# A change to a kernel

A Trainium2 kernel in Tile. Each change is traced through the code before it is run; then its result is given, and at the end why.

## The inputs

From the reference program:

~~~python
D_MODEL = 1024
BATCH = 1
SEQ = 1024
DEPTH = 1
DEC_BATCH = 8
DEC_SEQ = 16
PAST_LEN = 1024
CHUNK = 64
HEAD_DIM = 64
N_HEADS = D_MODEL // HEAD_DIM
N_HEADS_SB = N_HEADS // 2
N_HEADS_CB = N_HEADS - N_HEADS_SB
W_SB = N_HEADS_SB * HEAD_DIM
W_CB = N_HEADS_CB * HEAD_DIM
MIX_WIDTH = W_SB + W_CB
BAND_CHUNKS = 8
BAND = BAND_CHUNKS * CHUNK
REL_MAX = 128
D_FF = -(-8 * D_MODEL // (3 * 256)) * 256
PLE_DIM = 256
QBLOCK = 128
EPS = 1e-6
kernel_name = "hymba_stickbreak_chunkband_stream_step"
_drawn_inputs = setup_inputs
def setup_inputs(seed: int = 0) -> dict:
    key = jax.random.key(seed)
    ks = jax.random.split(key, 24)
    n = jax.random.normal
    f = jnp.float32
    lb = min(BAND, PAST_LEN)
    return {
        "x_prompt": n(ks[0], (BATCH, SEQ, D_MODEL), f),
        "x_sample": n(ks[1], (DEC_BATCH, DEC_SEQ, D_MODEL), f),
        "p_prompt": n(ks[2], (DEPTH, BATCH, SEQ, PLE_DIM), f),
        "p_sample": n(ks[3], (DEPTH, DEC_BATCH, DEC_SEQ, PLE_DIM), f),
        "cache_sb_k": n(ks[4], (DEPTH, DEC_BATCH, PAST_LEN, N_HEADS_SB, HEAD_DIM), f),
        "cache_sb_v": n(ks[5], (DEPTH, DEC_BATCH, PAST_LEN, N_HEADS_SB, HEAD_DIM), f),
        "cache_cb_k": n(ks[6], (DEPTH, DEC_BATCH, lb, N_HEADS_CB, HEAD_DIM), f),
        "cache_cb_v": n(ks[7], (DEPTH, DEC_BATCH, lb, N_HEADS_CB, HEAD_DIM), f),
        "g_mix": 1.0 + 0.05 * n(ks[8], (DEPTH, D_MODEL), f),
        "w_in": n(ks[9], (DEPTH, D_MODEL, 3 * MIX_WIDTH), f) * D_MODEL ** -0.5,
        "rel_table": 0.5 * n(ks[10], (DEPTH, 2 * REL_MAX + 1, N_HEADS_CB), f),
        "g_out_sb": 1.0 + 0.05 * n(ks[11], (DEPTH, W_SB), f),
        "g_out_cb": 1.0 + 0.05 * n(ks[12], (DEPTH, W_CB), f),
        "w_out": n(ks[13], (DEPTH, MIX_WIDTH, D_MODEL), f) * MIX_WIDTH ** -0.5,
        "g_ffn": 1.0 + 0.05 * n(ks[14], (DEPTH, D_MODEL), f),
        "w_gate": n(ks[15], (DEPTH, D_MODEL, D_FF), f) * D_MODEL ** -0.5,
        "w_up": n(ks[16], (DEPTH, D_MODEL, D_FF), f) * D_MODEL ** -0.5,
        "w_down": n(ks[17], (DEPTH, D_FF, D_MODEL), f) * D_FF ** -0.5,
        "g_ple": 1.0 + 0.05 * n(ks[18], (DEPTH, D_MODEL), f),
        "w_ple_gate": n(ks[19], (DEPTH, D_MODEL, D_MODEL), f) * D_MODEL ** -0.5,
        "w_ple_proj": n(ks[20], (DEPTH, PLE_DIM, D_MODEL), f) * PLE_DIM ** -0.5,
        "g_final": 1.0 + 0.05 * n(ks[21], (D_MODEL,), f),
    }
def setup_inputs(seed=0):
    import zlib
    import numpy as np
    out = dict(_drawn_inputs(seed))
    spreads = {}
    factors = {'g_ple': 21.545}
    for name, (base, spread) in spreads.items():
        noise = np.random.default_rng([zlib.crc32(name.encode()), seed]).standard_normal(out[name].shape)
        drawn = base * np.exp(spread * noise) if base else spread * noise
        out[name] = __import__('jax').numpy.asarray(drawn.astype(out[name].dtype))
    for name, factor in factors.items():
        out[name] = (out[name] * factor).astype(out[name].dtype)
    return out
~~~

## The kernel

This version passes the check below. Parts that the changes do not touch are left out, as marked.

~~~python
from contextlib import ExitStack
from itertools import zip_longest
import numpy as np
import concourse.bacc as _bacc
import concourse.bass as bass
import concourse.tile as tile
from concourse import mybir
from concourse._compat import with_exitstack
from concourse.bass_utils import run_bass_kernel_spmd as _run
from concourse.masks import make_identity
F32 = mybir.dt.float32
F32R = mybir.dt.float32r
BF16 = mybir.dt.bfloat16
AF = mybir.ActivationFunctionType
ALU = mybir.AluOpType
AX = mybir.AxisListType
PSUM = bass.MemoryType.PSUM
DRAM = bass.MemoryType.DRAM
P = 128
D = 1024
KT = 8
NP = 8
NT = 9
HD = 64
DFF = 2816
EPS = 1e-6
NEG = -1e30
LATE = 3
OB, TB = 1, 1
def interleave(main, side, ratio):
    due = 0.0
    for _ in main:
        due += ratio
        while due >= 1.0:
            due -= 1.0
            if next(side, "end") == "end":
                due = float("-inf")
    for _ in side:
        pass
@with_exitstack
def tile_hymba_step(
# ... lines 42 to 52 left out
    w_in: bass.AP,
    rel: bass.AP,
    rel_new: bass.AP,
    g_out_sb: bass.AP,
# ... lines 57 to 77 left out
):
    nc = tc.nc
    V, A, G, T = nc.vector, nc.scalar, nc.gpsimd, nc.tensor
    cst = ctx.enter_context(tc.tile_pool(name="cst", bufs=1))
    dram = ctx.enter_context(tc.tile_pool(name="dram", bufs=1, space=DRAM))
    ident = cst.tile([P, P], F32, name="ident")
    make_identity(nc, ident)
    identb = cst.tile([P, P], BF16, name="identb")
    V.tensor_copy(identb, ident)
    maskb = cst.tile([P, P], BF16, name="maskb")
    G.memset(maskb, 0.0)
    G.affine_select(out=maskb, in_=maskb, pattern=[[-1, P]], compare_op=ALU.is_ge, fill=NEG, base=-1,
                    channel_multiplier=1)
    nhalf = cst.tile([P, 16], F32, name="nhalf")
    V.memset(nhalf, -0.5)
    g_out = cst.tile([P, KT], F32, name="g_out")
    zero = cst.tile([P, P], F32, name="zero")
# ... lines 95 to 100 left out
    def mm3(out, ah, al, bh, bl, start, stop):
        T.matmul(out, lhsT=ah, rhs=bh, start=start, stop=False)
        T.matmul(out, lhsT=ah, rhs=bl, start=False, stop=False)
        T.matmul(out, lhsT=al, rhs=bh, start=False, stop=stop)
    def sub(eng, out, a, hi):
        eng.tensor_tensor(out, a, hi.bitcast(F32), op=ALU.subtract)
    def rstd_of(pool, ss, n, scale, tag):
        r = pool.tile([P, n], F32, name="r_" + tag, tag="r_" + tag)
        V.tensor_scalar(r[:, :n], ss, scale, EPS, op0=ALU.mult, op1=ALU.add)
        G.tensor_tensor(r[:, :n], r[:, :n], nhalf[:, :n], op=ALU.pow)
        return r
    def load_row(pool, src, tag):
        t_ = pool.tile([P, D], F32, name="row_" + tag, tag=tag)
        nc.sync.dma_start(t_, src.broadcast_to([P, D]))
        return t_
    class Chunks:
        def __init__(self, pool, pre, width, raws, pairs):
            self.pool, self.pre, self.width, self.raws, self.pairs = pool, pre, width, raws, pairs
        def raw(self, src, k, n):
            r = self.pool.tile([P, self.width], F32, name=self.pre + "raw", tag=self.pre + "raw", bufs=self.raws)
            v = r[:, : k * n].rearrange("p (k n) -> p k n", k=k)
            nc.sync.dma_start(v, src)
            return v
        def pair(self, k, n):
            out = []
            for part in ("hi", "lo"):
                t_ = self.pool.tile([P, self.width], F32R, name=self.pre + part, tag=self.pre + part, bufs=self.pairs)
                out.append(t_[:, : k * n].rearrange("p (k n) -> p k n", k=k))
            return out
        def parts(self, v, k, n, cuts, eng=None):
            h, l = self.pair(k, n)
            s = k // cuts
            for i in range(cuts):
                o = slice(i * s, (i + 1) * s)
                A.copy(h[:, o], v[:, o])
                sub(eng or G, l[:, o], v[:, o], h[:, o])
            return h, l
        def load(self, src, k, n, cuts=2):
            return self.parts(self.raw(src, k, n), k, n, cuts)
    def cols(w, c, n=256):
        return w[:, c * n : (c + 1) * n].rearrange("(k p) c -> p k c", p=P)
    class Transposed:
        def __init__(self):
            self.t = [[[None, None] for g in range(3)] for n in "hl"]
        def add(self, pool, half, name):
            for n in range(2):
                for g in range(3):
                    self.t[n][g][half] = pool.tile([P, KT // 2, 384], F32R, name=f"{name}{'hl'[n]}{g}{half}")
        def rows(self, g, k):
            return [self.t[n][g][k // 4][:, k % 4] for n in range(2)]
        def tok(self, t, k):
            g, o = divmod(t, 3)
            return [v[:, o * P : (o + 1) * P] for v in self.rows(g, k)]
        def dst(self, t, half):
            g, o = divmod(t, 3)
            return [self.t[n][g][half][:, :, o * P : (o + 1) * P] for n in range(2)]
    def transposed(pst, h, hT, t):
        for half in range(2):
            dh, dl = hT.dst(t, half)
            pt = pst.tile([P, 512], F32, name="pt", tag="T")
            for j in range(4):
                c = (half * 4 + j) * P
                T.transpose(pt[:, j * P : (j + 1) * P], h[:, c : c + P], ident)
            pv = pt.rearrange("p (k n) -> p k n", k=4)
            A.copy(dh, pv)
            sub(V, dl, pv, dh)
    def normed(pool, x, g_row, t, bufs=2):
        h = pool.tile([P, D], F32, name="hrow", tag="hrow", bufs=bufs)
        ss = pool.tile([P, 1], F32, name="ss", tag="ss")
        A.activation(h, x, AF.Square, accum_out=ss)
        r = rstd_of(pool, ss, 1, 1.0 / D, "n")
        V.scalar_tensor_tensor(h, x, r[:, 0:1], g_row, op0=ALU.mult, op1=ALU.mult)
        return h
    qkT = [[[dram.tile([4, P, NT * P], F32, name=f"{nm}T{g}{n}") for n in "hl"] for nm in "qk"] for g in range(2)]
    vhl = [dram.tile([2, NT * P, 512], F32, name=f"v{g}") for g in range(2)]
    mixp = [dram.tile([NP * P, P], F32, name=f"mixp{i}") for i in range(8)]
    proj = dram.tile([NT * P, D], F32, name="proj")
    mixs = [dram.tile([8 * P, HD], F32, name=f"mixs{i}") for i in range(2)]
    kv_prompt = {(0, 1): sb_k_p, (0, 2): sb_v_p, (1, 1): cb_k_p, (1, 2): cb_v_p}
    kv_sample = {(0, 1): sb_k_s, (0, 2): sb_v_s, (1, 1): cb_k_s, (1, 2): cb_v_s}
    def qkv_group(grp, ch, hT, stg, pso, pst):
        def parts(n, src, scale=1.0):
            hl = [stg.tile([P, 384], F32R, name=f"st{x}", tag=f"st{x}")[:, :n] for x in "hl"]
            if scale == 1.0:
                A.copy(hl[0], src)
                sub(V, hl[1], src, hl[0])
            else:
                A.activation(hl[0], src, AF.Copy, scale=scale)
                V.scalar_tensor_tensor(hl[1], src, scale, hl[0].bitcast(F32), op0=ALU.mult, op1=ALU.subtract)
            return [x.bitcast(F32) for x in hl]
        def transposed_out(w, c, g, hl):
            for x in range(2):
                nc.sync.dma_start(qkT[grp][w][x][c, :, g * 384 : (g + 1) * 384], hl[x])
        order = [(w, c) for w in (1, 2, 0) for c in range(2)]
        for i, (w, c) in enumerate(order):
                if i == 0:
                    nxt = ch.load(cols(w_in[0], (grp * 3 + w) * 2 + c), KT, 256, 4)
                wh, wl = nxt
                if i + 1 < len(order):
                    w2, c2 = order[i + 1]
                    nxt = ch.load(cols(w_in[0], (grp * 3 + w2) * 2 + c2), KT, 256, 2)
                if w == 0:
                    for pr in range(2):
                        m = slice(pr * P, (pr + 1) * P)
                        for g in range(3):
                            ps = pso.tile([P, 384], F32, name="ps", tag="O")
                            for k in range(KT):
                                mm3(ps, wh[:, k, m], wl[:, k, m], *hT.rows(g, k), k == 0, k == KT - 1)
                            transposed_out(0, c * 2 + pr, g, parts(384, ps, HD**-0.5))
                            yield
                    continue
                for g in range(3):
                    st = stg.tile([P, 3, 256], F32, name="st", tag="st", bufs=2)
                    for o in range(3):
                        ps = pso.tile([P, 256], F32, name="ps", tag="O")
                        for k in range(KT):
                            mm3(ps, *hT.tok(g * 3 + o, k), wh[:, k], wl[:, k], k == 0, k == KT - 1)
                        (V.tensor_copy if o % 2 else A.copy)(st[:, o], ps)
                        if o < 2:
                            yield
                    if w == 1:
                        for pr in range(2):
                            pt = pst.tile([P, 384], F32, name="pt", tag="T")
                            for o in range(3):
                                T.transpose(pt[:, o * P : (o + 1) * P], st[:, o, pr * P : (pr + 1) * P], ident)
                            transposed_out(1, c * 2 + pr, g, parts(384, pt))
                    else:
                        sv = stg.tile([P, 12, 2, HD], F32R, name="sv", tag="sv", bufs=1)
# ... lines 229 to 250 left out
    def decode(ch, dk):
        sel = dk.tile([P, 2, P], F32, name="sel")
        nc.sync.dma_start(sel, consts[:, 0:256].rearrange("p (a b) -> p a b", a=2))
        causal = dk.tile([P, 16], F32, name="causal")
        nc.sync.dma_start(causal, consts[:, 256:272])
        bias = dk.tile([P, 528], F32, name="bias")
        nc.sync.dma_start(bias, rel_new)
        new = {}
        def sample(grp, what):
            if what == "v":
                t_ = dk.tile([P, 2, 4, 2, HD], F32R, name="sv")
                nc.sync.dma_start(t_.bitcast(F32).rearrange("p c h x d -> p c (h x d)"),
                                  vhl[grp][:, NP * P :, :].rearrange("c p n -> p c n"))
                new[grp, what] = [t_[:, :, :, x, :] for x in range(2)]
                return
            for x in range(2):
                t_ = dk.tile([P, 4, P], F32R, name=f"s{what}{x}", tag=f"s{what}{x}")
                nc.sync.dma_start(t_.bitcast(F32), qkT[grp]["qk".index(what)][x][:, :, NP * P :].rearrange("c p n -> p c n"))
                new.setdefault((grp, what), []).append(t_)
# ... lines 270 to 272 left out
        for i in range(2):
            pair = [dk.tile([P, 4, P], F32R, name=f"qbd{i}{j}") for j in range(2)]
# ... lines 275 to 286 left out
        raws, split = {}, {}
        def fetch(i):
            kind, n, c = seq[i]
            grp, b = batch[n]["grp"], batch[n]["b"]
            src = ((cache_sb_k, cache_cb_k) if kind == "k" else (cache_sb_v, cache_cb_v))[grp]
            src = src[0, b, c * 256 : (c + 1) * 256]
            raws[i] = ch.raw(src.rearrange("(n p) h d -> p n (h d)", p=P), 2, 512)
        def prepare(i):
# ... lines 295 to 303 left out
            if c == 0:
# ... lines 305 to 316 left out
                st["w"] = dk.tile([P, nkc[grp] * 256 + 16], F32, name="wdec", tag="w", bufs=2)
# ... lines 318 to 320 left out
            for m in range(2):
                pt = ps["d"].tile([P, 512], F32, name="pt", tag="T")
# ... lines 323 to 335 left out
        def flip(srcs):
            pt = ps["d"].tile([P, 512], F32, name="pt", tag="T")
            for i, src in enumerate(srcs):
                T.transpose(pt[:, i * P : (i + 1) * P], src, ident)
            wt = dk.tile([P, 3, 2, P], F32R, name="wt", tag="wt", bufs=2)[:, : len(srcs)]
            wv = wt.rearrange("p n q (h x i) -> p (n q h) x i", h=4, x=2)
            pv = pt[:, : len(srcs) * P].rearrange("p (m i) -> p m i", i=16)
            A.copy(wv[:, :, 0, :], pv)
            sub(V, wv[:, :, 1, :], pv, wv[:, :, 0, :])
            return wt
        def scores(st, c, kh, kl):
            grp = st["grp"]
            nk = 272 if c == nkc[grp] - 1 else 256
            q, w = st["q"], st["w"][:, c * 256 : c * 256 + nk]
            sc = ps["s"].tile([P, 512], F32, name="sdec", tag="S")[:, :nk]
            for pr in range(4):
                mm3(sc, q[0][:, pr], q[1][:, pr], kh[:, pr], kl[:, pr], pr == 0, pr == 3)
            if grp == 0:
                A.activation(w, sc, AF.Sigmoid)
            else:
                mx = dk.tile([P, 1], F32, name="mx", tag="mx", bufs=4)
                V.tensor_tensor_reduce(w, sc, bias[:, c * 256 : c * 256 + nk], 1.0,
                                       -3e38 if st["mx"] is None else st["mx"], ALU.add, ALU.max, accum_out=mx)
                st["mx"] = mx
        def weights(st):
            n_old = nkc[st["grp"]] * 256
            n_all = n_old + 16
            if st["grp"] == 0:
                w = st["w"]
                G.tensor_tensor(w[:, n_old:], w[:, n_old:], causal, op=ALU.mult)
                keep = dk.tile([P, n_all], F32, name="keep", tag="keep", bufs=1)
                G.tensor_scalar(keep, w, -1.0, 1.0, op0=ALU.mult, op1=ALU.add)
                rev = keep[:, ::-1]
                V.tensor_tensor_scan(rev, rev, zero[:, 0:1].to_broadcast([P, n_all]), 1.0, op0=ALU.mult, op1=ALU.add)
                V.tensor_tensor(w[:, : n_all - 1], w[:, : n_all - 1], keep[:, 1:], op=ALU.mult)
                st["rs"] = None
            else:
                w, mx = st["w"], st["mx"]
                sm = dk.tile([P, 1], F32, name="sm", tag="sm", bufs=2)
                rs = dk.tile([P, 1], F32, name="rs", tag="rs", bufs=2)
                V.tensor_scalar(mx, mx, -1.0, None, op0=ALU.mult)
                A.activation(w, w, AF.Exp, bias=mx, accum_out=sm)
                V.reciprocal(rs, sm)
                st["rs"] = rs
            wn = dk.tile([P, P], F32, name="wn", tag="wn", bufs=2)
# ... lines 381 to 384 left out
        def outputs(st, c, vh, vl, wt):
            if c == 0:
                st["acc"] = ps["a"].tile([P, 2, 256], F32, name="acc", tag="A")
            acc, last = st["acc"], nkc[st["grp"]] - 1
            def add(wt_, vh_, vl_, first, last):
                for q in range(2):
                    s = wt_[:, q]
                    T.matmul(acc[:, q], lhsT=s, rhs=vh_[:, q], start=(first and q == 0), stop=False)
                    T.matmul(acc[:, q], lhsT=s, rhs=vl_[:, q], start=False, stop=(last and q == 1))
            if c == 0:
                add(wt[:, 0], *new[st["grp"], "v"], True, False)
                if st["grp"] == 0 and st["b"] == 7:
                    sample(1, "v")
            for n in range(2):
                add(wt[:, n + (c == 0)], *[v[:, n].rearrange("p (q c) -> p q c", q=2) for v in (vh, vl)], False, c == last and n == 1)
        def finish(st):
            b, acc = st["b"], st["acc"]
            own = dk.tile([P, 2, 64], F32, name="own", tag="own", bufs=2)
            av = acc.rearrange("p q (h d) -> p q h d", h=4)
            for h in range(4):
                s = slice(h * 32, h * 32 + 32)
                (V.tensor_copy if h % 2 else A.copy)(own[s], av[s, :, h, :])
            po = ps["d"].tile([P, 64], F32, name="po", tag="T")
            for q in range(2):
                T.matmul(po, lhsT=sel[:, q], rhs=own[:, q], start=(q == 0), stop=(q == 1))
            ss = dk.tile([P, 1], F32, name="ssd", tag="ssd", bufs=2)
            on = dk.tile([P, 64], F32, name="on", tag="on", bufs=2)
            ow = dk.tile([P, 64], F32, name="ow", tag="ow", bufs=2)
            if st["rs"] is not None:
                V.tensor_scalar(on, po, st["rs"], None, op0=ALU.mult)
            else:
                V.tensor_copy(on, po)
            A.activation(ow, on, AF.Square, accum_out=ss)
            r = rstd_of(dk, ss, 1, 1.0 / HD, "d")
            V.tensor_scalar(ow, on, r[:, 0:1], None, op0=ALU.mult)
            nc.sync.dma_start(mixs[st["grp"]][b * P : (b + 1) * P, :], ow)
        fetch(0)
        fetch(1)
        prepare(0)
        for i, (kind, n, c) in enumerate(seq):
            if i + 2 < len(seq):
                fetch(i + 2)
            late = i + 1 < len(seq) and seq[i + 1][2] == 0 and kind == "k"
            if i + 1 < len(seq) and not late:
                prepare(i + 1)
            h, l, wt = split.pop(i)
            if kind == "k":
                scores(batch[n], c, h, l)
                if c == nkc[batch[n]["grp"]] - 1:
                    weights(batch[n])
            else:
                outputs(batch[n], c, h, l, wt)
                if c == nkc[batch[n]["grp"]] - 1:
                    finish(batch[n])
# ... lines 439 to 441 left out
    def attention(ap_, ps, lag):
        def prepare(p8):
            grp, pr = divmod(p8, 4)
            st = {"pr": pr, "grp": grp}
            if grp:
                st["rs"] = ap_.tile([P, NP, 2], F32, name="rsum", tag="rsum", bufs=2)
            return st
        def head(st, hh):
            grp, pr = st["grp"], st["pr"]
            hs = slice(hh * 64, hh * 64 + 64)
            (qh, ql), (kh, kl) = [[qkT[grp][w][x][pr] for x in range(2)] for w in range(2)]
            hd = {}
            for nm, parts in (("qq", (ql, qh) if hh else (qh, ql)), ("kkh", (kh, kh))):
                t_ = ap_.tile([P, D], F32R, name=nm, tag=nm, bufs=2)
                for i in range(2):
                    nc.sync.dma_start(t_[i * 64 : i * 64 + 64].bitcast(F32), parts[i][hs, :D])
                hd[nm] = t_
            if hh == 0:
                st["kl"] = ap_.tile([P, D], F32R, name="kl", tag="kl", bufs=2)
                nc.sync.dma_start(st["kl"].bitcast(F32), kl[:, :D])
            hd["kl"], hd["qh"] = st["kl"][hs], hd["qq"][hs]
            vv = ap_.tile([P, NP, 2, HD], F32R, name="vv", tag="vv", bufs=2)
            hc = ((pr % 2) * 2 + hh) * P
            nc.sync.dma_start(
                vv.bitcast(F32).rearrange("p t x d -> p t (x d)"),
                vhl[grp][pr // 2, : NP * P, hc : hc + P].rearrange("(t p) n -> p t n", p=P),
            )
            hd["v"] = vv
            if st["grp"]:
                toep = ap_.tile([P, D], F32, name="toep", tag="keepa", bufs=3)[:, :640]
                nc.sync.dma_start(toep, rel[st["pr"] * 2 + hh])
                G.memset(toep[0:64, 576:640], NEG)
                G.memset(toep[64:128, 0:64], NEG)
                hd["toep"] = toep
            st[hh] = hd
        def scores(st, hh, t):
            grp, hd = st["grp"], st[hh]
            kb0 = max(0, t - 4) if grp else 0
            n = (t + 1 - kb0) * P
            w = ap_.tile([P, D], F32, name="w", tag="wa", bufs=lag + 1)[:, :n]
            cut = {5: 384, 6: 512, 7: 512, 8: 512}.get(n // P, n)
            qs = slice(t * P, (t + 1) * P)
            mx = None
            for lo, hi in ((0, cut), (cut, n)):
                if lo == hi:
                    break
                sc = ps["s"].tile([P, 512], F32, name="S", tag="S")[:, : hi - lo]
                kc = slice(kb0 * P + lo, kb0 * P + hi)
                diag = not grp and hi == n
                T.matmul(sc, lhsT=hd["qq"][:, qs], rhs=hd["kkh"][:, kc], start=True, stop=False)
                T.matmul(sc, lhsT=hd["qh"][:, qs], rhs=hd["kl"][:, kc], start=False, stop=not diag)
                if diag:
                    T.matmul(sc[:, hi - lo - P :], lhsT=identb, rhs=maskb, start=False, stop=True)
                if not grp:
                    A.activation(w[:, lo:hi], sc, AF.Sigmoid)
                else:
                    m = ap_.tile([P, 1], F32, name="mxp", tag="mxp", bufs=6)
                    V.tensor_tensor_reduce(w[:, lo:hi], sc, hd["toep"][:, 640 - n + lo : 640 - n + hi], 1.0,
                                           -3e38 if mx is None else mx, ALU.add, ALU.max, accum_out=m)
                    mx = m
            if not grp:
                keep = ap_.tile([P, D], F32, name="keep", tag="keepa", bufs=3)[:, :n]
                V.tensor_scalar(keep, w, -1.0, 1.0, op0=ALU.mult, op1=ALU.add)
                rev = keep[:, ::-1]
                V.tensor_tensor_scan(rev, rev, zero[:, 0:1].to_broadcast([P, n]), 1.0, op0=ALU.mult, op1=ALU.add)
                G.tensor_tensor(w[:, : n - 1], w[:, : n - 1], keep[:, 1:], op=ALU.mult)
            else:
                V.tensor_scalar(mx, mx, -1.0, None, op0=ALU.mult)
                A.activation(w, w, AF.Exp, bias=mx, accum_out=st["rs"][:, t, hh : hh + 1])
            return w
        def flip(st, hh, t, w):
            grp = st["grp"]
            g = t // 2
            kb0 = max(0, t - 4) if grp else 0
            base = max(0, 2 * g - 4) if grp else 0
            if t % 2 == 0:
                st["wt"] = [ap_.tile([P, 8, 256], F32R, name=f"wt{n}", tag=f"wta{n}", bufs=2) for n in "hl"]
            wth, wtl = st["wt"]
            nb = t + 1 - kb0
            for c0 in range(0, nb, 4):
                c1 = min(c0 + 4, nb)
                pt = ps["t"].tile([P, 512], F32, name="pt", tag="T")
                for c in range(c0, c1):
                    T.transpose(pt[:, (c - c0) * P : (c - c0 + 1) * P], w[:, c * P : (c + 1) * P], ident)
                pv = pt[:, : (c1 - c0) * P].rearrange("p (k n) -> p k n", n=P)
                ks = slice(kb0 + c0 - base, kb0 + c1 - base)
                qs = slice((t % 2) * P, (t % 2) * P + P)
                A.copy(wth[:, ks, qs], pv)
                sub(V, wtl[:, ks, qs], pv, wth[:, ks, qs])
            return st["wt"]
        def outputs(st, hh, g, wt):
            wth, wtl = wt
            grp = st["grp"]
            og, gq = divmod(g, 2)
            base = max(0, 2 * g - 4) if grp else 0
            nkb = 2 * g + 2 - base
            if gq == 0:
                st["po"] = ps["o"].tile([P, 512], F32, name="po", tag="O")
            po = st["po"]
            order = [2 * g] + [kb for kb in range(base, 2 * g + 2) if kb != 2 * g]
            for i, kb in enumerate(order):
                c0, c1 = 0, 256
                if kb == 2 * g + 1:
                    c0 = P
                if grp and kb == 2 * g - 4:
                    c1 = P
                vs = st[hh]["v"][:, kb].rearrange("p a d -> p (a d)")
                dst = po[:, gq * 256 + c0 : gq * 256 + c1]
                T.matmul(dst, lhsT=vs, rhs=wth[:, kb - base, c0:c1], start=(i == 0), stop=False)
                T.matmul(dst, lhsT=vs, rhs=wtl[:, kb - base, c0:c1], start=False, stop=(i == nkb - 1))
            if gq == 1:
                if hh == 0 and og == 0:
                    st["ob"] = ap_.tile([P, D], F32, name="ob", tag="ob", bufs=OB)
                own, other = slice(hh * 64, hh * 64 + 64), slice(64 - hh * 64, 128 - hh * 64)
                tmp = ap_.tile([P, 512], F32, name="obt", tag="obt", bufs=TB)
                A.copy(tmp[own], po[other])
                V.tensor_tensor(st["ob"][own, og * 512 : og * 512 + 512], po[own], tmp[own], op=ALU.add)
        def finish(st):
            pr, grp, ob = st["pr"], st["grp"], st["ob"]
            osb = ap_.tile([P, NP, P], F32, name="osb", tag="osb", bufs=1)
            on = ap_.tile([P, NP, P], F32, name="on", tag="on", bufs=1)
            for og in range(2):
                pt = ps["t"].tile([P, 512], F32, name="pt", tag="T")
                for j in range(4):
                    o = (og * 4 + j) * P
                    T.transpose(pt[:, j * P : (j + 1) * P], ob[:, o : o + P], ident)
                h = slice(og * 4, og * 4 + 4)
                A.copy(osb[:, h], pt.rearrange("p (t c) -> p t c", t=4))
                A.activation(on[:, h], osb[:, h], AF.Square)
            ss = ap_.tile([P, 2 * NP], F32, name="sso", tag="sso", bufs=2)
            V.tensor_reduce(ss, on.rearrange("p t (h d) -> p (t h) d", h=2), axis=AX.X, op=ALU.add)
            if grp:
                rs = st["rs"].rearrange("p t h -> p (t h)")
                V.reciprocal(rs, rs)
                V.tensor_tensor(ss, ss, rs, op=ALU.mult)
                V.tensor_tensor(ss, ss, rs, op=ALU.mult)
                r = rstd_of(ap_, ss, 2 * NP, 1.0 / HD, "o")
                G.tensor_tensor(r, r, rs, op=ALU.mult)
            else:
                r = rstd_of(ap_, ss, 2 * NP, 1.0 / HD, "o")
            for og in range(2):
                h, r8 = slice(og * 4, og * 4 + 4), r[:, og * 8 : og * 8 + 8]
                G.tensor_tensor(on[:, h].rearrange("p t (h d) -> p (t h) d", h=2),
                                osb[:, h].rearrange("p t (h d) -> p (t h) d", h=2),
                                r8.unsqueeze(2).broadcast_to([P, 8, HD]), op=ALU.mult)
            nc.sync.dma_start(mixp[grp * 4 + pr][:, :].rearrange("(t p) c -> p t c", p=P), on)
        def run(p8s):
            units = [(pr, hh, t) for pr in p8s for hh in range(2) for t in range(NP)]
            ws, wts = {}, {}
            for i in range(len(units) + lag + 3 + 2):
                if i < len(units):
                    pr, hh, t = units[i]
                    if t == 3:
                        if hh == 0:
                            head(st[pr], 1)
                        elif pr < 7:
                            st[pr + 1] = prepare(pr + 1)
                            head(st[pr + 1], 0)
                    ws[i] = scores(st[pr], hh, t)
                j = i - lag
                if 0 <= j < len(units):
                    pr, hh, t = units[j]
                    wts[j] = flip(st[pr], hh, t, ws.pop(j))
                k = j - 2
                if 0 <= k < len(units):
                    pr, hh, t = units[k]
                    wt = wts.pop(k)
                    if t % 2:
                        outputs(st[pr], hh, t // 2, wt)
                m = k - 1
                if 0 <= m < len(units) and units[m][1:] == (1, NP - 1):
                    finish(st[units[m][0]])
                yield
        st = {0: prepare(0)}
        head(st[0], 0)
        return run
    left, right = ExitStack(), ExitStack()
    ps = {}
    def pool(stack, name, side, bufs=1):
        return stack.enter_context(tc.tile_pool(name=name, bufs=bufs, side=side, reuse_waits="tile"))
    def banks(stack, side, **n):
        for k, m in n.items():
            ps[k] = stack.enter_context(
                tc.tile_pool(name=f"ps_{k}_{len(pool_names)}", bufs=m, space=PSUM, side=side, reuse_waits="tile")
            )
            pool_names.append(k)
    pool_names = []
    def advance(main, side, ratio, steps=None):
        due, n = 0.0, 0
        while steps is None or n < steps:
            if next(main, "end") == "end":
                break
            n += 1
            due += ratio
            while due >= 1.0:
                due -= 1.0
                next(side, None)
        return n
    banks(right, "right", d=2, a=1)
    banks(left, "left", t=2, o=2, s=1)
    ch = Chunks(pool(left, "w1", "left"), "w", 2048, 1, 2)
    hp = pool(left, "h1", "left")
    stg = pool(left, "stg", "left", 2)
    hT = Transposed()
    hT.add(hp, 0, "hT")
    hT.add(hp, 1, "hT")
    with tc.tile_pool(name="x1", bufs=2, side="right") as xp:
        for t in range(NT):
            x = xp.tile([P, D], F32, name="x", tag="x", bufs=4)
            nc.sync.dma_start(x, x_tok[t])
            if t == 0:
                g_row = load_row(xp, g_mix[0:1, :], "grow")
            transposed(ps["t"], normed(xp, x, g_row, t, 3), hT, t)
    for _ in qkv_group(0, ch, hT, stg, ps["o"], ps["t"]):
        pass
    for i, g in enumerate((g_out_sb, g_out_cb)):
        nc.sync.dma_start(g_out[:, i * 4 : i * 4 + 4], g.rearrange("o (k p) -> p (o k)", p=P))
    dstack = ExitStack()
    dp = pool(dstack, "dA", "right")
    dec = decode(Chunks(dp, "d", 1088, 2, 2), dp)
    advance(qkv_group(1, ch, hT, stg, ps["o"], ps["t"]), dec, 0.9)
    left.close()
    banks(left, "left", s=2, t=2, o=1)
    at = pool(left, "at", "left")
    att = attention(at, ps, 3)(range(8))
    pstack = ExitStack()
    pp = pool(pstack, "pp", "left", 2)
    def embed():
        wc = Chunks(pp, "p", 1024, 1, 2)
        wj = [wc.load(w_ple_proj[0][:, c * 512 : c * 512 + 512].rearrange("(k p) c -> p k c", p=P), 2, 512)
              for c in range(2)]
        for t in range(NT):
            pn = pp.tile([P, 256], F32, name="pn", tag="pn")
            nc.sync.dma_start(pn, p_tok[t])
            pt = ps["t"].tile([P, 512], F32, name="pt", tag="T")
            for j in range(2):
                T.transpose(pt[:, j * P : (j + 1) * P], pn[:, j * P : (j + 1) * P], ident)
            pT = [pp.tile([P, 2, P], F32R, name=f"pT{n}", tag=f"pT{n}") for n in "hl"]
            pv = pt[:, :256].rearrange("p (k n) -> p k n", k=2)
            A.copy(pT[0], pv)
            sub(V, pT[1], pv, pT[0])
            for c in range(2):
                ps_ = ps["s"].tile([P, 512], F32, name="pj", tag="S")
                for k in range(2):
                    mm3(ps_, pT[0][:, k], pT[1][:, k], wj[c][0][:, k], wj[c][1][:, k], k == 0, k == 1)
                o = pp.tile([P, 512], F32, name="pjo", tag="pjo", bufs=1)
                A.copy(o, ps_)
                nc.sync.dma_start(proj[t * P : (t + 1) * P, c * 512 : c * 512 + 512], o)
                yield
    def both(a, b, start, ratio):
        due = 0.0
        for n, _ in enumerate(a):
            yield
            if n < start:
                continue
            due += ratio
            while due >= 1.0:
                due -= 1.0
                next(b, None)
    pj = embed()
    advance(both(att, pj, 4, 0.5), dec, 0.4, 4 * 2 * NP)
    for _ in pj:
        pass
    pstack.close()
    advance(att, dec, 0.7, 44)
    for _ in dec:
        pass
    dstack.close()
    right.close()
    hT = Transposed()
    hT.add(pool(ctx, "h3", "right"), 0, "hU")
    xr = pool(ctx, "xr", "right")
    x1 = [xr.tile([P, D], F32, name=f"x1_{t}") for t in range(NT)]
    mp = pool(dstack, "mp", "right", 2)
    wp = Chunks(pool(dstack, "wA", "right"), "w", 1024, 1, 2)
    banks(dstack, "right", m=2)
    ms = [None]
    def mix(k):
        if k % 4 == 0:
            ms[0] = mp.tile([P, 512], F32, name="ms", tag="ms", bufs=1)
            for b in range(8):
                nc.sync.dma_start(ms[0][b * 16 : b * 16 + 16, :].rearrange("p (h d) -> p h d", h=8),
                                  mixs[k // 4][b * P : (b + 1) * P, :].rearrange("(h i) d -> i h d", h=8))
        for g in range(3):
            n = min(3, NP - g * 3)
            m = mp.tile([P, 3, P], F32, name="mixn", tag="mixn", bufs=3)
            nc.sync.dma_start(m[:, :n], mixp[k][g * 384 : g * 384 + n * P, :].rearrange("(t p) c -> p t c", p=P))
            pt = ps["m"].tile([P, 384], F32, name="pt", tag="M")
            for o in range(3):
                t = g * 3 + o
                src = m[:, o] if t < NP else ms[0][:, (k % 4) * P : (k % 4 + 1) * P]
                T.transpose(pt[:, o * P : (o + 1) * P], src, ident)
            h, l = hT.rows(g, k)
            gk = g_out[:, k : k + 1]
            A.activation(h, pt, AF.Copy, scale=gk)
            V.scalar_tensor_tensor(l, pt, gk, h.bitcast(F32), op0=ALU.mult, op1=ALU.subtract)
            yield
    def half_out():
        for k in range(4):
            yield from mix(k)
        for c in range(4):
            wh, wl = wp.load(w_out[0, :512, c * 256 : (c + 1) * 256].rearrange("(k p) c -> p k c", p=P), 4, 256)
            for t in range(NT):
                if c == 0:
                    nc.sync.dma_start(x1[t], x_tok[t])
                acc = ps["m"].tile([P, 256], F32, name="acc", tag="M")
                for k in range(4):
                    mm3(acc, *hT.tok(t, k), wh[:, k], wl[:, k], k == 0, k == 3)
                xs = x1[t][:, c * 256 : (c + 1) * 256]
                V.tensor_tensor(xs, xs, acc, op=ALU.add)
                yield
    side = half_out()
    advance(att, side, 1.5)
    left.close()
    hT.add(pool(ctx, "h3b", "left"), 1, "hU")
    gr = pool(ctx, "gr", "left")
    lstack = ExitStack()
    p3 = pool(lstack, "ph3", "left", 2)
    wo = Chunks(p3, "o", 1024, 1, 4)
    w_b = [
        wo.parts(wo.raw(w_out[0, 512:, c * 256 : c * 256 + 256].rearrange("(k p) c -> p k c", p=P), 4, 256), 4, 256, 1)
        for c in range(4)
    ]
    for k in range(4, 8):
        for _ in mix(k):
            next(side, None)
    for _ in side:
        pass
    dstack.close()
    ch = Chunks(pool(ctx, "w3", "right"), "w", 2048, 2, 2)
    ps_o = ctx.enter_context(tc.tile_pool(name="p3o", bufs=4, space=PSUM, reuse_waits="tile"))
    ps_t = ctx.enter_context(tc.tile_pool(name="p3t", bufs=2, space=PSUM, reuse_waits="tile"))
    g_row = load_row(gr, g_ffn[0:1, :], "grow")
    nxt = ch.load(cols(w_gate[0], 0), KT, 256)
    for t in range(NT):
        for half in range(2):
            acc = ps_o.tile([P, 512], F32, name="acc", tag="O")
            for c in range(2):
                wh, wl = w_b[half * 2 + c]
                for k in range(4):
                    mm3(acc[:, c * 256 : c * 256 + 256], *hT.tok(t, 4 + k), wh[:, k], wl[:, k], k == 0, k == 3)
            xs = x1[t][:, half * 512 : half * 512 + 512]
            V.tensor_tensor(xs, xs, acc, op=ALU.add)
        transposed(ps_t, normed(p3, x1[t], g_row, t), hT, t)
    lstack.close()
    p5 = pool(ctx, "ph5", "left")
    with tc.tile_pool(name="ph4", bufs=2) as p4:
        def gated(cf, w, sg, ready=None):
            wh, wl = ready or ch.load(cols((w_gate, w_up)[w][0], cf), KT, 256)
            if w == 0:
                out = (p4.tile([P, 2, NT * P], F32, name="sg", tag="sg", bufs=1),)
            else:
                out = tuple(p4.tile([P, 2, NT * P], F32R, name=f"act{n}", tag=f"act{n}", bufs=1) for n in "hl")
            for f, g in ((0, 0), (0, 1), (1, 0), (1, 1), (0, 2), (1, 2)):
                    ps = ps_o.tile([P, 384], F32, name="ps", tag="O")
# ... lines 797 to 800 left out
                    t_ = p4.tile([P, 384], F32, name="tmp", tag="tmp")
# ... lines 802 to 809 left out
        def down(cf, act, w, last=None):
            wh, wl = w
            for t in range(NT):
                s = slice(t * P, (t + 1) * P)
                for half in range(2):
                    o = slice(half * 512, half * 512 + 512)
                    ps = ps_o.tile([P, 512], F32, name="ps", tag="O")
                    for f in range(2):
                        mm3(ps, act[0][:, f, s], act[1][:, f, s], wh[:, f, o], wl[:, f, o], f == 0, f == 1)
                    V.tensor_tensor(x1[t][:, o], x1[t][:, o], ps, op=ALU.add)
                if last:
                    last(t)
        def down_weights(cf):
            return ch.load(w_down[0, cf * 256 : (cf + 1) * 256, :].rearrange("(f p) c -> p f c", p=P), 2, D)
        def gate_weights(c):
            return ch.load(cols(w_ple_gate[0], c), KT, 256, 2)
        ss = [p5.tile([P, 4], F32, name=f"ss{t}") for t in range(NT)]
        def gate(c, w, t):
            o = slice(c * 256, (c + 1) * 256)
            pj = p5.tile([P, 256], F32, name="pj", tag="pj", bufs=4)
            nc.sync.dma_start(pj, proj[t * P : (t + 1) * P, o])
            ps = ps_o.tile([P, 256], F32, name="ps", tag="O")
            for k in range(KT):
                mm3(ps, *hT.tok(t, k), w[0][:, k], w[1][:, k], k == 0, k == KT - 1)
            sg = p5.tile([P, 256], F32, name="sgp", tag="sgp", bufs=2)
            A.activation(sg, ps, AF.Sigmoid)
            V.tensor_tensor(sg, sg, pj, op=ALU.mult)
            (V if c == 3 else G).tensor_tensor(x1[t][:, o], x1[t][:, o], sg, op=ALU.add)
            A.activation(sg, x1[t][:, o], AF.Square, accum_out=ss[t][:, c : c + 1])
# ... lines 839 to 848 left out
        def close(t):
            transposed(ps_t, normed(p4, x1[t], g_row, t), hT, t)
            if t >= LATE:
                gate(0, w_g, t - LATE)
# ... lines 853 to 856 left out
    for c in range(1, 4):
        w_g = gate_weights(c)
        for t in range(NT):
            gate(c, w_g, t)
            if c == 2:
                part = p5.tile([P, 1], F32, name="part", tag="part", bufs=NT)
# ... lines 863 to 865 left out
            if c == 3:
                r = p5.tile([P, 1], F32, name="r", tag="r", bufs=4)
# ... lines 868 to 872 left out
INPUTS = (
# ... lines 874 to 877 left out
OUT_SHAPES = (
# ... lines 879 to 882 left out
def _consts():
    c = np.zeros((P, 272), np.float32)
    for h in range(4):
        for x in range(2):
            for i in range(16):
                for q in range(2):
                    c[h * 32 + x * 16 + i, q * P + (q * 4 + h) * 16 + i] = 1.0
    for h in range(8):
        for i in range(16):
            c[h * 16 + i, 256 : 256 + i] = 1.0
    return c
def kernel(**inputs):
# ... lines 895 to 907 left out
    aps = {
        n: nc.dram_tensor(f"in_{n}", a.shape, mybir.dt.from_np(a.dtype), kind="ExternalInput").ap()
        for n, a in arrays.items()
    }
    outs = [
        nc.dram_tensor(f"out_{i}", s, F32, kind="ExternalOutput").ap() for i, s in enumerate(OUT_SHAPES)
# ... lines 914 to 919 left out
~~~

## The check

Each version is built for the chip and then run in the instruction-level simulator with its race detector on. The run must end, and the outputs must be finite and agree with the reference within bounds. A version can fail by a data race, a semaphore race, a deadlock, NaN or inf, wrong values, a read of memory that it has not written, or a refusal by the build. The simulator fills memory that was never written with NaN and refuses most reads of bytes that still belong to an earlier tile. Tile gives a tile its slot at its first write; tiles of one tag take their slots in the order in which the code first writes them, while other ready work may be reordered; a deadlock over slots is found when the kernel is built. The race detector takes semaphore waits and drains, with what follows from them, as order. Queue order serves between TensorE's matmuls and transposes, except in the row-tile case below; on another engine it does not order a compute instruction's write after an earlier compute instruction's read, whatever the distance. It also counts as data races, when nothing orders them, two engines on one PSUM bank and 32-partition quadrant, reads included; two matmuls from different row tiles of one tiling mode into one bank and quadrant; and two Pool instructions in which different Q7 cores both read or both write the same 16 partitions, the cores being counted from each operand's start partition. A wait on an engine's compute instruction covers its earlier compute instructions. Most reads of SBUF or PSUM bytes last written under another tensor's name are refused, padding included.

## Change 1, to the kernel above

~~~diff
--- before.py
+++ after.py
@@ -27,6 +27,7 @@
 NEG = -1e30
 LATE = 3
 OB, TB = 1, 1
+LAG, RAWS, PT = 5, 2, 2
 def interleave(main, side, ratio):
     due = 0.0
     for _ in main:
@@ -114,10 +115,11 @@
         nc.sync.dma_start(t_, src.broadcast_to([P, D]))
         return t_
     class Chunks:
-        def __init__(self, pool, pre, width, raws, pairs):
+        def __init__(self, pool, pre, width, raws, pairs, raw_width=None):
             self.pool, self.pre, self.width, self.raws, self.pairs = pool, pre, width, raws, pairs
+            self.raw_width = raw_width or width
         def raw(self, src, k, n):
-            r = self.pool.tile([P, self.width], F32, name=self.pre + "raw", tag=self.pre + "raw", bufs=self.raws)
+            r = self.pool.tile([P, self.raw_width], F32, name=self.pre + "raw", tag=self.pre + "raw", bufs=self.raws)
             v = r[:, : k * n].rearrange("p (k n) -> p k n", k=k)
             nc.sync.dma_start(v, src)
             return v
@@ -467,18 +469,22 @@
                 vhl[grp][pr // 2, : NP * P, hc : hc + P].rearrange("(t p) n -> p t n", p=P),
             )
             hd["v"] = vv
-            if st["grp"]:
-                toep = ap_.tile([P, D], F32, name="toep", tag="keepa", bufs=3)[:, :640]
-                nc.sync.dma_start(toep, rel[st["pr"] * 2 + hh])
-                G.memset(toep[0:64, 576:640], NEG)
-                G.memset(toep[64:128, 0:64], NEG)
-                hd["toep"] = toep
             st[hh] = hd
+            if st["grp"] and (pr or hh):
+                bias(st, hh)
+        def bias(st, hh):
+            toep = ap_.tile([P, (7 + hh) * P], F32, name="toep", tag=f"keep{2 + hh}")[:, :640]
+            nc.sync.dma_start(toep, rel[st["pr"] * 2 + hh])
+            G.memset(toep[0:64, 576:640], NEG)
+            G.memset(toep[64:128, 0:64], NEG)
+            st[hh]["toep"] = toep
         def scores(st, hh, t):
             grp, hd = st["grp"], st[hh]
+            if grp and "toep" not in hd:
+                bias(st, hh)
             kb0 = max(0, t - 4) if grp else 0
             n = (t + 1 - kb0) * P
-            w = ap_.tile([P, D], F32, name="w", tag="wa", bufs=lag + 1)[:, :n]
+            w = ap_.tile([P, (t + 1) * P], F32, name="w", tag=f"wa{t}")[:, :n]
             cut = {5: 384, 6: 512, 7: 512, 8: 512}.get(n // P, n)
             qs = slice(t * P, (t + 1) * P)
             mx = None
@@ -500,7 +506,7 @@
                                            -3e38 if mx is None else mx, ALU.add, ALU.max, accum_out=m)
                     mx = m
             if not grp:
-                keep = ap_.tile([P, D], F32, name="keep", tag="keepa", bufs=3)[:, :n]
+                keep = ap_.tile([P, (5 + t % 4) * P], F32, name="keep", tag=f"keep{t % 4}")[:, :n]
                 V.tensor_scalar(keep, w, -1.0, 1.0, op0=ALU.mult, op1=ALU.add)
                 rev = keep[:, ::-1]
                 V.tensor_tensor_scan(rev, rev, zero[:, 0:1].to_broadcast([P, n]), 1.0, op0=ALU.mult, op1=ALU.add)
@@ -515,7 +521,7 @@
             kb0 = max(0, t - 4) if grp else 0
             base = max(0, 2 * g - 4) if grp else 0
             if t % 2 == 0:
-                st["wt"] = [ap_.tile([P, 8, 256], F32R, name=f"wt{n}", tag=f"wta{n}", bufs=2) for n in "hl"]
+                st["wt"] = [ap_.tile([P, 6 + g % 2 * 2, 256], F32R, name=f"wt{n}", tag=f"wta{n}{g % 2}") for n in "hl"]
             wth, wtl = st["wt"]
             nb = t + 1 - kb0
             for c0 in range(0, nb, 4):
@@ -532,12 +538,9 @@
         def outputs(st, hh, g, wt):
             wth, wtl = wt
             grp = st["grp"]
-            og, gq = divmod(g, 2)
             base = max(0, 2 * g - 4) if grp else 0
             nkb = 2 * g + 2 - base
-            if gq == 0:
-                st["po"] = ps["o"].tile([P, 512], F32, name="po", tag="O")
-            po = st["po"]
+            po = ps["t"].tile([P, 512], F32, name="pt", tag="T")
             order = [2 * g] + [kb for kb in range(base, 2 * g + 2) if kb != 2 * g]
             for i, kb in enumerate(order):
                 c0, c1 = 0, 256
@@ -546,16 +549,15 @@
                 if grp and kb == 2 * g - 4:
                     c1 = P
                 vs = st[hh]["v"][:, kb].rearrange("p a d -> p (a d)")
-                dst = po[:, gq * 256 + c0 : gq * 256 + c1]
+                dst = po[:, c0:c1]
                 T.matmul(dst, lhsT=vs, rhs=wth[:, kb - base, c0:c1], start=(i == 0), stop=False)
                 T.matmul(dst, lhsT=vs, rhs=wtl[:, kb - base, c0:c1], start=False, stop=(i == nkb - 1))
-            if gq == 1:
-                if hh == 0 and og == 0:
-                    st["ob"] = ap_.tile([P, D], F32, name="ob", tag="ob", bufs=OB)
-                own, other = slice(hh * 64, hh * 64 + 64), slice(64 - hh * 64, 128 - hh * 64)
-                tmp = ap_.tile([P, 512], F32, name="obt", tag="obt", bufs=TB)
-                A.copy(tmp[own], po[other])
-                V.tensor_tensor(st["ob"][own, og * 512 : og * 512 + 512], po[own], tmp[own], op=ALU.add)
+            if hh == 0 and g == 0:
+                st["ob"] = ap_.tile([P, D], F32, name="ob", tag="ob", bufs=OB)
+            own, other = slice(hh * 64, hh * 64 + 64), slice(64 - hh * 64, 128 - hh * 64)
+            tmp = ap_.tile([P, 256], F32, name="obt", tag="obt", bufs=2)
+            A.copy(tmp[own], po[other, :256])
+            V.tensor_tensor(st["ob"][own, g * 256 : g * 256 + 256], po[own, :256], tmp[own], op=ALU.add)
         def finish(st):
             pr, grp, ob = st["pr"], st["grp"], st["ob"]
             osb = ap_.tile([P, NP, P], F32, name="osb", tag="osb", bufs=1)
@@ -588,7 +590,7 @@
         def run(p8s):
             units = [(pr, hh, t) for pr in p8s for hh in range(2) for t in range(NP)]
             ws, wts = {}, {}
-            for i in range(len(units) + lag + 3 + 2):
+            for i in range(len(units) + lag + 2 + 2):
                 if i < len(units):
                     pr, hh, t = units[i]
                     if t == 3:
@@ -602,7 +604,7 @@
                 if 0 <= j < len(units):
                     pr, hh, t = units[j]
                     wts[j] = flip(st[pr], hh, t, ws.pop(j))
-                k = j - 2
+                k = j - 1
                 if 0 <= k < len(units):
                     pr, hh, t = units[k]
                     wt = wts.pop(k)
@@ -658,12 +660,12 @@
         nc.sync.dma_start(g_out[:, i * 4 : i * 4 + 4], g.rearrange("o (k p) -> p (o k)", p=P))
     dstack = ExitStack()
     dp = pool(dstack, "dA", "right")
-    dec = decode(Chunks(dp, "d", 1088, 2, 2), dp)
-    advance(qkv_group(1, ch, hT, stg, ps["o"], ps["t"]), dec, 0.9)
+    dec = decode(Chunks(dp, "d", 1088, RAWS, 2, 1024), dp)
+    advance(qkv_group(1, ch, hT, stg, ps["o"], ps["t"]), dec, 0.8)
     left.close()
-    banks(left, "left", s=2, t=2, o=1)
+    banks(left, "left", s=2, t=3)
     at = pool(left, "at", "left")
-    att = attention(at, ps, 3)(range(8))
+    att = attention(at, ps, LAG)(range(8))
     pstack = ExitStack()
     pp = pool(pstack, "pp", "left", 2)
     def embed():
@@ -676,7 +678,7 @@
             pt = ps["t"].tile([P, 512], F32, name="pt", tag="T")
             for j in range(2):
                 T.transpose(pt[:, j * P : (j + 1) * P], pn[:, j * P : (j + 1) * P], ident)
-            pT = [pp.tile([P, 2, P], F32R, name=f"pT{n}", tag=f"pT{n}") for n in "hl"]
+            pT = [pp.tile([P, 2, P], F32R, name=f"pT{n}", tag=f"pT{n}", bufs=PT) for n in "hl"]
             pv = pt[:, :256].rearrange("p (k n) -> p k n", k=2)
             A.copy(pT[0], pv)
             sub(V, pT[1], pv, pT[0])
~~~

### Trace

**Step 1. Hunks in order.**
- Constants `LAG, RAWS, PT = 5, 2, 2`.
- `Chunks` gains `raw_width`, which sets only the raw tile's width.
- `head` stops making `toep` inline. A new `bias(st, hh)` makes it under tag `keep2` or `keep3`.
- `scores`: `bias` is called if `toep` is absent, and `w` moves from tag `wa` to `wa{t}`, width (t+1)·128.
- `keep` moves to tag `keep{t % 4}`, width (5 + t%4)·128.
- `flip`: `wt` moves to tags `wtah0/1` and `wtal0/1`, with 6 or 8 blocks.
- `outputs`: one `po` per g from `ps["t"]` tag `T`, using 256 columns; `obt` is 256 wide with 2 buffers.
- `run`: `k = j - 1`, and the range ends at len + lag + 4.
- Decode takes raw width 1024 and ratio 0.8; left banks become s=2, t=3; lag goes from 3 to 5; `pT` names its 2 buffers.

**Step 2. Raw width.** `fetch` calls `ch.raw(..., 2, 512)`, so k·n = 1024 exactly fits. Pairs keep 1088. Other `Chunks` pass no `raw_width`, so `raw_width or width` gives their old width. Decode's `prepare` is partly left out; any further raw use there cannot be read.

**Step 3. Are the `w` slots long-lived enough?** Pool `at` has bufs=1, so `wa{t}` has one slot. Unit 0 writes `wa0` at i=0 and `flip` reads it at i=5. Unit 8 rewrites it at i=8. For t=7, unit 7 is flipped at i=12 and rewritten at i=15. Width: group 0 has n=(t+1)·128, group 1 has n=min(t+1, 5)·128. Both fit.

**Step 4. `keep` sizes.** t=0 and 4 share 5·128 and need 128 and 640. t=3 and 7 share 8·128 and need 512 and 1024. t=1/5 have 768 and t=2/6 have 896. The last reader, `G.tensor_tensor(w..., keep[:, 1:])`, is emitted in the same `scores` call, four units before the next writer. Closed.

**Step 5. Can `toep` take a slot that is still needed later, making a cycle?**
- Pair 4 is the first of group 1. `head(st[4], 0)` runs at unit (3,1,3), before the `keep2` use of (3,1,6). There `pr` = 0 and `hh` = 0, so `if st["grp"] and (pr or hh)` is false and no tile is made.
- `scores(4,0,0)` finds no key and calls `bias`, after every `keep` of group 0. `st[hh]` and `hd` are one dict, so `hd["toep"]` then exists.
- `head(st[4], 1)` at (4,0,3) takes `keep3`, last used at (3,1,7).
- `head(st[5], 0)` at (4,1,3) takes `keep2`, whose `toep` was last read by (4,0,7).
- `head(st[5], 1)` at (5,0,3) takes `keep3`, last read by (4,1,7).

Every new first write follows its predecessor's readers in code, so no cycle exists here. The tiles hold 896 and 1024 columns and 640 are used. The DMA writes all 640 and the memsets overlay two blocks. Reads run from 640−n to 640, inside what was written.

**Step 6. `wt`.** Group 0 needs 2g+2 blocks: 2, 4, 6, 8 for g=0..3, against 6, 8, 6, 8 held. Group 1 at g=3 has base 2: t=7 has kb0=3, so ks is 1..5 and nkb=6. For g=0 the tile is written at j=0 and 1 and read by `outputs` at k=1, j=2; the next tile of that tag is written at j=4. For g=3, k=7 falls at j=8, and its tag is reused at j=10. Unwritten corners: kb=2g+1 reads only columns 128.. (`c0 = P`), and kb=2g−4 reads only the even t (`c1 = P`). Both match what `flip` writes.

**Step 7. PSUM accumulation in the new `po`.** The first matmul is kb=2g over columns 0:256 with `start=True`. By the Trainium skill's PSUM page it clears the bits of the whole bank on the written quadrants and overwrites. The lhsT has 128 columns (hi and lo of 64), so all 128 partitions are covered. Later matmuls touch subsets of 0:256 and accumulate. Only `:256` is read, so remains of an earlier `pt` are never seen. Each tile is a whole bank, with no second group in it. The old pair of groups in one bank is gone.

**Step 8. Does anything read the bank from two engines at once?** `A.copy(tmp[own], po[other, :256])` is followed by a V add that reads `tmp[own]`, so V waits for A. V has one PSUM and one SBUF input. The next user of the slot waits for the tile's release. No Pool access reaches PSUM.

**Step 9. Bank count.** Right holds d=2, a=1; left holds s=2, t=3: 8 of 8. Later, m=2 joins after the right ones close: 7. Then 4+2=6. `ps["o"]` has no user left after `left.close()`: `outputs` no longer names it, and `qkv_group` has finished.

**Step 10. Is there a slot cycle with the larger lag?** `vv` has two buffers. Head h+2 makes its `vv` at i=8h+11, while `outputs` for head h, t=5 is emitted after it in the same iteration and t=7 at i=8h+13. So the new DMA waits for work later in the code. That work needs `wt` of head h, `po`, `obt` and `ob`; none needs `vv` of head h+2, whose first reader is `outputs` at i≥8h+23. The scheduler may place the DMA later. Nothing between consumes it, so the wait ends. `qq`, `kkh` and `kl` are read only in `scores`, finished by then.

**Step 11. Tag `T` and `ob`.** `po` is drained within its own call, given `tmp` (2 slots) and `ob` (1 slot). Pair p's `finish` comes at i=16p+22, and pair p+1's first `outputs` (t=1) at i=16p+23, so `ob` is free in code order. Four g of 256 columns on each half fill all 1024 before the transposes. The last `finish` needs i=len+lag+1, and the range reaches len+lag+3.

**Step 12. Interleaving.** Ratio 0.8 makes decode later relative to the group 1 projection, so its reads of `qkT[1]` and `vhl[1]` move away from their writers. Attention has run 64+44=108 iterations before `half_out`; `finish` of pair 3 is at i=70, so `mixp[0..3]` are written. `mixp[4..7]` are read after attention is exhausted. `half_out` gets about 29·1.5=43 steps there, past its 12 `mix` steps, before `mix(4)` replaces `ms[0]`.

**Step 13. Space.** Per partition, `w` goes from 16 to 18 KiB, `keep` from 12 to 13, `wt` from 32 to 28, and `obt` stays at 2. The sum falls by 1 KiB, and decode raws fall by 512 bytes.

**Step 14. Forecast.** No fault follows from the printed lines. The riskiest new access is `toep` in the `keep2` slot. It is closed by `if st["grp"] and (pr or hh)` with the late call in `scores`. The `vv` wait of step 10 comes second and has no cycle. A pass is expected.

Verdict before the run: it passes the check (chance of passing: 90 in 100).

### Result

The version passed the check.

## Why change 1 passed

A near version deadlocked:

~~~text
DeadlockException: Deadlock detected!
Tile mixn_10267 (needed by I-10268, InstDMACopy from kernel.py::725) is waiting for a slot of tag 'mixn' (without tag= or offset=, a tile's tag is its name) of pool 'mp' (bufs=3); all of that tag's slots are held by mixn_10188, mixn_10230, mixn_10238.
Tile wraw_11359 (needed by I-11360, InstDMACopy from kernel.py::123) is waiting for a slot of tag 'wraw' (without tag= or offset=, a tile's tag is its name) of pool 'wA' (bufs=1); all of that tag's slots are held by wraw_11118.
[cut]
~~~

From that version to this one (the hunks that bear on the fault; 6 others are left out):

~~~diff
--- before.py
+++ after.py
@@ -469,13 +470,17 @@
             )
             hd["v"] = vv
-            if st["grp"]:
-                toep = ap_.tile([P, (7 + hh) * P], F32, name="toep", tag=f"keep{2 + hh}")[:, :640]
-                nc.sync.dma_start(toep, rel[st["pr"] * 2 + hh])
-                G.memset(toep[0:64, 576:640], NEG)
-                G.memset(toep[64:128, 0:64], NEG)
-                hd["toep"] = toep
             st[hh] = hd
+            if st["grp"] and (pr or hh):
+                bias(st, hh)
+        def bias(st, hh):
+            toep = ap_.tile([P, (7 + hh) * P], F32, name="toep", tag=f"keep{2 + hh}")[:, :640]
+            nc.sync.dma_start(toep, rel[st["pr"] * 2 + hh])
+            G.memset(toep[0:64, 576:640], NEG)
+            G.memset(toep[64:128, 0:64], NEG)
+            st[hh]["toep"] = toep
         def scores(st, hh, t):
             grp, hd = st["grp"], st[hh]
+            if grp and "toep" not in hd:
+                bias(st, hh)
             kb0 = max(0, t - 4) if grp else 0
             n = (t + 1 - kb0) * P
~~~

The change gives `toep` and `keep` the single-slot tags `keep2` and `keep3`, so the easiest break is a `toep` that takes `keep2` too early. `head(st[4], 0)` runs at unit (3,1,3), while group 0 still needs `keep2` for the `keep` of (3,1,6). A `toep` written there would hold the slot until its last reader, `scores` at (4,0,7). By then `wa6` must have passed from (3,1,6) to (4,0,6), and that release needs the very `keep` that waits.

`if st["grp"] and (pr or hh):` is false for pair 4, head 0. `if grp and "toep" not in hd:` makes the tile in `scores` at (4,0,0), after the last group 0 `keep`. The later `toep` writes follow their predecessors' readers.

The near version makes every `toep` inside `head` under the same single-slot tags, and it deadlocks. Its printed message names only `mixn` and `wraw`. Those are likely downstream. The `keep2` pair is not in the printed part.

The kernel before the change had `tag="keepa", bufs=3`, which left slots beside an early `toep`. The deciding rule, from the check's text, is that tiles of one tag are first written in code order.

The trace in hindsight. The forecast was right. Step 5 decided it: it placed `head(st[4], 0)` before the `keep2` use of (3,1,6) and quoted the condition that skips the tile there. The recounts agree: `vv` at i=8h+11 against outputs at 8h+11 and 8h+13, `finish` at 16p+22 against 16p+23, 108 iterations, 8 banks, and 1 KiB less in the attention pool. Step 2 left open a further raw use in the partly left-out `prepare`; the pass shows that nothing there broke the check. The pass also settles the slot doubts of steps 10 and 11 for the build, and shows no failure from the lag and ratio changes. It settles nothing about the chip.

To carry over. When tiles with different lifetimes are moved onto a shared single-slot tag, list their first writes in code order across the phase change, and check that no long-lived tile is written before a short-lived one which its own readers depend on.
